# A change to a kernel

A Trainium2 kernel in raw Bass. Each change is traced through the code before it is run; then its result is given, and at the end why.

## The inputs

From the reference program:

~~~python
D_MODEL = 1024
BATCH = 1
SEQ = 256
DEPTH = 2
N_HEADS_A = 8
HEAD_DIM_A = 64
KV_LATENT = 256
IDX_HEADS = 8
IDX_DIM = 64
TOPK_MAX = 256
Q_BLOCK = 128
SSM_D_INNER = 1024
SSM_HEADS = 16
SSM_HEAD_DIM = SSM_D_INNER // SSM_HEADS
SSM_GROUPS = 2
SSM_STATE = 128
SSM_CONV = 4
SSM_CHUNK = 128
SC_WIDTH = D_MODEL
SC_CONV = 3
D_FF = -(-8 * D_MODEL // (3 * 256)) * 256
EPS = 1e-6
A_SIZES = (N_HEADS_A * HEAD_DIM_A, KV_LATENT, IDX_HEADS * IDX_DIM, IDX_DIM, IDX_HEADS)
B_SIZES = (SSM_D_INNER, SSM_D_INNER + 2 * SSM_GROUPS * SSM_STATE, SSM_HEADS)
D_IN_EVEN = sum(A_SIZES) + sum(B_SIZES)
D_OUT_EVEN = N_HEADS_A * HEAD_DIM_A + SSM_D_INNER
DEPTH_2 = 1
NORM_EPS = 1e-6
HG_HEADS = 4
HG_KDIM = 128
HG_VDIM = 128
HG_CHUNK = 64
HG_WIDTH = HG_HEADS * HG_KDIM
ATT_GROUPS = ((128, 1), (512, 4), (2048, 16))
ATT_N_GROUPS = 3
ATT_HEADS_PER_GROUP = 4
ATT_HEAD_DIM = 64
ATT_BLOCK = 128
ATT_WIDTH = ATT_N_GROUPS * ATT_HEADS_PER_GROUP * ATT_HEAD_DIM
PEER_HEADS = 8
def setup_inputs(seed=0):
    out = dict(first_inputs(seed))
    for name, value in second_inputs(seed + 1).items():
        if name != "x":
            out[name + "_2"] = value
    return out
def setup_inputs(seed=0):
    import zlib
    import numpy as np
    out = dict(_drawn_inputs(seed))
    spreads = {}
    factors = {'l0_kv_norm': 4.246,
     'l1_ffn_norm': 2.712,
     'norm1_g_2': 2.761,
     'hg_norm_g_2': 13.186,
     'hg_lb_logits_2': 43.493,
     'q_norm_g_2': 6.319,
     'k_norm_g_2': 25.147,
     'norm2_g_2': 24.288}
    for name, (base, spread) in spreads.items():
        noise = np.random.default_rng([zlib.crc32(name.encode()), seed]).standard_normal(out[name].shape)
        drawn = base * np.exp(spread * noise) if base else spread * noise
        out[name] = __import__('jax').numpy.asarray(drawn.astype(out[name].dtype))
    for name, factor in factors.items():
        out[name] = (out[name] * factor).astype(out[name].dtype)
    return out
~~~

## The kernel

This version passes the check below. Parts that the changes do not touch are left out, as marked.

~~~python
from contextlib import ExitStack
import concourse.bass as bass
import numpy as np
from concourse import mybir
ALU = mybir.AluOpType
ACT = mybir.ActivationFunctionType
AX = mybir.AxisListType
F32 = mybir.dt.float32
F32R = mybir.dt.float32r
U32 = mybir.dt.uint32
P = 128
S = 256
NT = S // P
# ... lines 14 to 31 left out
PEER_H, PEER_K, NKEYS = 8, 16, 128
GATED = 48
EARLY = NKEYS - GATED
BUILD_ITERS = 4
BUILD_UNITS = GATED // BUILD_ITERS
BUILD_GROUPS = S // (4 * BUILD_ITERS)
# ... lines 38 to 49 left out
NVEC = _n
ROW = {}
_n = 0
for _name, _w in (("kv_norm", KV), ("A_log", SSM_H), ("dt_bias", SSM_H), ("D", SSM_H)):
    ROW[_name] = (_n, _n + _w)
    _n += _w
NROW = _n
LATE_SCALE = (0, 1, 2, 3, 5, 6)
SUMS_BEFORE = {1: 0, 2: 1, 3: 2, 5: 3, 6: 5}
SCALED_SUMS = (1, 2, 3)
NTH = {0: 0, 1: 1, 2: 2, 3: 3, 6: 4}
class Phase:
    def __init__(self, name, iters, units, first):
        assert iters == 1 or units % SLOTS == 0
        self.name, self.iters, self.units, self.first = name, iters, units, first
def pipeline_phases(name, n, m, up):
    iters = (n - 1) // m
    left = n - iters * m
    return [(f"{name}_head", 1, up), (f"{name}_loop", iters, m * (up + 1)),
            (f"{name}_tail", 1, (left - 1) * (up + 1) + 1)]
def stream_phases():
    out = [("l0_index", 1, 8),
           ("l0_feature", 1, 16),
           ("l0_z", 1, KC),
           ("l0_out", 1, 12)]
    out += pipeline_phases("ffn0", FC, 4, 2)
    out += pipeline_phases("sc", KC, 2, 3)
    out += pipeline_phases("ffn1", FC, 4, 2)
    out += [("l2_token", 1, KC + 2),
            ("l2_mix", 1, 24),
# ... lines 80 to 86 stand in the diff
        phases[name] = Phase(name, iters, units, first)
        first += iters * units
    return phases, first
PHASES, NUNITS = stream_phases()
def loop_turns(n, m, q):
    return len(range(q, n, m))
def bank_turns():
    out = []
    def norm(n):
        out.extend((f"hT{n}_{j}", (4, 6, 5, 7)[j], 1) for j in range(4))
    def attention(name, n, logit_banks, at, pt, o):
        for i in range(n + 2):
            if i < n:
                for b in range(logit_banks[i]):
                    out.append((f"{name}_s{i}_{b}", at[i % len(at)] + b, 1))
            if 1 <= i <= n:
                for b in range(logit_banks[i - 1]):
                    out.append((f"{name}_pT{i - 1}_{b}", pt + b, 1))
            if i >= 2:
                out.append((f"{name}_o{i - 2}", o[i % len(o)], 1))
    norm(0)
    out += [("rb0", 7, 1), ("idx0", 0, 1), ("idx1", 1, 1), ("idx2", 2, 1), ("ckv0", 3, 1), ("ckv1", 4, 1)]
    out += [("small", 5, 1), ("q0", 6, 1), ("q1", 7, 1)]
    out += [("il0", 0, 1), ("il1", 1, 1), ("il2", 2, 1), ("il3", 5, 1)]
    out += [("cT", 3, 1), ("KT0", 4, 1), ("KT1", 3, 1), ("il4", 0, 1), ("il5", 1, 1), ("V0", 4, 1), ("V1", 3, 1)]
    for i in range(NT * H_A):
        out += [(f"dsa_s{i}", 0, 1), (f"dsa_pT{i}", 4, 1)]
    out += [("dsa_o0", 5, 1), ("dsa_o1", 5, 1)]
    out += [("x0", 6, 6), ("x1", 7, 6)]
    out += [("acs", 1, 1), ("BT", 2, 1), ("cb", 3, 1), ("ab0", 3, 1), ("xsT0", 1, 1), ("xsT2", 2, 1)]
# ... lines 117 to 147 left out
    out += [(f"early{q}", 4 + q, EARLY // 4) for q in range(4)]
    out += [("sel0", 0, 1), ("sel1", 1, 1), ("iota", 1, 1)]
    out += [(f"G{q}", (0, 2, 3, 7)[q], S // 16) for q in range(4)]
    out += [(f"build{q}", 4 + q, GATED // 3) for q in range(3)]
    out += [(f"acc6_{k}", k, 1) for k in range(4)]
    return out
ANNOUNCED_ELSEWHERE = ("idx", "ckv", "q0", "q1", "x0", "x1", "z_", "acc", "ffn0_", "sc_", "ffn1_", "tok", "mix",
                       "gates", "pq", "early", "build", "iota")
def count_turns():
    used, full, at = [0] * 8, [0] * 8, {}
    for name, bank, iters in bank_turns():
        at[name] = (bank, used[bank], full[bank])
        used[bank] += iters
        if not name.startswith(ANNOUNCED_ELSEWHERE):
            full[bank] += iters
    return at
TURNS = count_turns()
def build(nc, stream, x, vec, row, row2, kv_w, br_w, key_w, spill, out):
# ... lines 166 to 170 left out
    with ctx:
# ... lines 172 to 195 left out
        mx8 = sb("mx8", [P, 8])
        A_hi, A_lo = sb("A_hi", [P, 2, S], F32R), sb("A_lo", [P, 2, S], F32R)
# ... lines 198 to 203 left out
        selT = sb("selT", [P, 3, S])
# ... lines 205 to 281 left out
        SEL = c.take(NT * 3 * P, "p (n w c) -> p n w c", n=NT, w=3)
        iota16 = c.take(16)
        assert c.at <= GATED * S
        G = arena[:, 0:NKEYS * S].rearrange("p (i t) -> p i t", t=S)
# ... lines 286 to 304 left out
        def ev(name):
            if name not in events:
                events[name] = sem(name)
            return events[name]
        def number(phase, e, i=0, k=1, more=0):
            p = PHASES[phase]
            return k * (p.first + e) + more if isinstance(i, int) and i == 0 else \
                i * (k * p.units) + (k * (p.first + e) + more)
        def slot(phase, e):
            return (PHASES[phase].first + e) % SLOTS
        def turn_of(phase, e, i=0, more=0):
            p = PHASES[phase]
            return (p.first + e) // SLOTS + more if isinstance(i, int) and i == 0 else \
                i * (p.units // SLOTS) + ((p.first + e) // SLOTS + more)
        def unit_in(phase, e, i=0):
# ... lines 320 to 324 left out
        def unit_used(phase, e, i=0):
            return halves_used, number(phase, e, i, 2, 2)
        def half_slot(phase, e, k):
            return (2 * (PHASES[phase].first + e) + k) % HSLOTS
        def before_turn(name, i=0):
            bank, n, _ = TURNS[name]
            return bank_free[bank], i + n
        def fills(name):
            return bank_full[TURNS[name][0]], 1
        def full(name, i=0):
            bank, _, n = TURNS[name]
            return bank_full[bank], i + (n + 1)
        def frees(name):
            return bank_free[TURNS[name][0]], 1
        def read_out(name, i=0):
            bank, n, _ = TURNS[name]
            return bank_free[bank], i + (n + 1)
        def bank(name):
            return psum[TURNS[name][0]]
        def chunk(j):
            return G[:, j, :] if isinstance(j, int) else G[:, bass.ds(j, 1), :].rearrange("p i t -> p (i t)")
# ... lines 346 to 349 left out
        class Chain:
# ... lines 351 to 358 left out
            def leave(self, iters):
                assert self.n - self.start == self.per, (self.n - self.start, self.per)
                self.n += self.per * (iters - 1)
                self.i = 0
        def over_chunks(eng, name, chunks, m, up, body, chain=None, per=0, second=None):
            iters = (chunks - 1) // m
            body(f"{name}_head", 0, 0, 0, 0, 0)
            with eng.Fori(0, iters) as i:
# ... lines 367 to 372 left out
                if chain:
                    chain.leave(iters)
            for n, j in enumerate(range(iters * m + 1, chunks)):
# ... lines 376 to 378 left out
            if second:
                second(f"{name}_tail", PHASES[f"{name}_tail"].units - 1, 0)
# ... lines 381 to 391 left out
        def _(sp):
# ... lines 393 to 401 left out
            for p in PHASES.values():
                if p.iters == 1:
# ... lines 404 to 410 left out
                elif p.name == "peer_build":
                    for n in range(GATED):
                        i, e = n // BUILD_UNITS, n % BUILD_UNITS
# ... lines 414 to 418 left out
                    for n in range(GATED - SPILL_LAG, GATED):
                        spill_late.append(n)
                elif p.name == "peer_rest":
                    for b in range(STAGED):
                        sp.wait_ge(ev(f"spilled{b}"), 16 * (GATED // STAGED))
                    sp.wait_ge(*full("G3", S // 16 - 1))
                    for n in range(GATED):
# ... lines 426 to 432 left out
                        elif n > SLOTS and n - SLOTS + BACK - 1 < GATED:
                            sp.wait_ge(ev("reweighed"), n - SLOTS)
                            back_one(n - SLOTS + BACK - 1)
                elif p.name == "peer_late":
                    for n in range(EARLY):
# ... lines 438 to 443 left out
                else:
                    with sp.Fori(0, p.iters) as i:
# ... lines 446 to 457 left out
        def _(pool):
# ... lines 459 to 476 left out
            nc.gpsimd.iota(iota128[:], [[1, P]], 0, 0,
# ... lines 478 to 485 left out
            for p in PHASES.values():
                if p.name in ("peer_late", "peer_rest"):
                    continue
                if p.iters == 1:
                    for e in range(p.units):
                        split_unit(p.name, e)
                else:
                    with pool.Fori(0, p.iters) as i:
# ... lines 494 to 504 left out
        def _(pe):
            mm = nc.tensor.matmul
            def transposes(name, blocks):
                pe.wait_ge(*before_turn(name))
                for q, v in enumerate(blocks):
                    last = nc.tensor.transpose(bank(name)[:, q * P:(q + 1) * P], v, ident[:])
                last.then_inc(*fills(name))
# ... lines 512 to 523 left out
            def passes(dst, w, x, start, stop, swap=False):
                for n, (a, b) in enumerate(((w[0], x[0]), (w[1], x[0]), (w[0], x[1]))):
# ... lines 526 to 532 left out
            def feature(dst, phase, e, i=0, after=None, between=None):
                for half in range(2):
                    pe.wait_ge(*half_split(phase, e, i, half))
                    for c in range(4):
                        k = 4 * half + c
                        if after is not None and k % 2 == 0:
                            pe.wait_ge(*read_out(f"hT{after}_{k // 2}"))
# ... lines 540 to 558 left out
            def rows_product(n, phase, e, lhs, first, final, i=0, after=None, opens=False):
                for h in range(2):
                    pe.wait_ge(*half_split(phase, e, i, h))
                    if after is not None:
                        pe.wait_ge(*read_out(after))
# ... lines 564 to 573 left out
            def attention_step(name, i, n, logits, values):
                if i < n:
                    for bk, parts in enumerate(logits(i)):
# ... lines 577 to 595 left out
            def mixer0():
# ... lines 597 to 608 left out
                def index_logits(j):
# ... lines 610 to 612 left out
                    for n, h in enumerate(heads):
# ... lines 614 to 769 left out
                def output(k):
                    lhs = (A_hi[:, k, :], A_lo[:, k, :]) if k < 2 else chunk_of_h(k % 8)
                    after = f"oT{k // 2}" if k < 4 else f"yT{(k - 4) // 2}"
                    rows_product("acc0", "l0_out", k, lhs, k == 0, k == 11, 0, after, k == 0)
# ... lines 774 to 805 left out
            def gated(n, name, chunks, m, nup, up, down):
                iters = (chunks - 1) // m
                up(f"{name}_head", 0, 0, 0, 0)
                spread_scale(n)
                with pe.Fori(0, iters) as i:
# ... lines 811 to 815 left out
                for j in range(iters * m, chunks):
# ... lines 817 to 821 left out
            def ffn(n, name):
# ... lines 823 to 827 left out
                def down(phase, e, q, turn, i, final=False):
                    pe.wait_ge(ev(f"{name}_act"), turn * 4 + (q + 1))
                    rows_product(f"acc{n}", phase, e, (A_hi[:, q % 2, :], A_lo[:, q % 2, :]), False, final, i)
                gated(n, name, FC, 4, 2, up, down)
            def short_conv():
# ... lines 833 to 839 left out
                def down(phase, e, q, turn, i, final=False):
                    pe.wait_ge(ev("sc_act"), turn * 2 + (q + 1))
                    rows_product("acc2", phase, e, (A_hi[:, q % 2, :], A_lo[:, q % 2, :]), False, final, i)
# ... lines 843 to 993 left out
                                      YBT[:, k, :], start=(k == 0), stop=(k == 1))
                    last.then_inc(*fills(f"brb{j}"))
                    if j == 0:
                        for k in range(4):
                            pe.wait_ge(*before_turn(f"acc5_{k}"))
                    if j >= 2:
                        out_rows(j - 2)
                out_rows(2)
                out_rows(3)
            def experts():
                for i in range(2):
                    for q in range(2):
                        pe.wait_ge(*before_turn(f"pq{q}", i))
                        for e in range(2):
                            feature(bank(f"pq{q}")[:, e * S:(e + 1) * S], "peer_q", 2 * q + e, i,
                                    6 if i == q == e == 0 else None)
                spread_scale(6)
                for q in range(2):
                    pe.wait_ge(*read_out(f"pq{q}", 1))
                pe.wait_ge(ev("keys_loaded"), 16)
                for j in range(8):
                    t, h0, half = j // 4, 4 * (j % 4 // 2), slice(64 * (j % 2), 64 * (j % 2) + 64)
                    pe.wait_ge(*before_turn(f"ps{j}"))
                    for n in range(4):
                        h = h0 + n
                        last = mm(bank(f"ps{j}")[:, n * P:(n + 1) * P], QP[half, h, t * P:(t + 1) * P],
                                  keys[half, h * P:(h + 1) * P], start=True, stop=True)
                    last.then_inc(*fills(f"ps{j}"))
                for phase, at in (("peer_early0", 0), ("peer_early1", PHASES["peer_early0"].iters)):
                    with pe.Fori(0, PHASES[phase].iters) as i:
# ... lines 1024 to 1033 stand in the diff
                    pe.wait_ge(ev("one_hot"), i * BUILD_GROUPS + (g + 1))
                    for n in range(4):
                        last = mm(bank(name)[:, n * P:(n + 1) * P], OH1[:, g % 2, n, :], OH2[:, g % 2, n, :],
                                  start=True, stop=True)
                    last.then_inc(*fills(name))
# ... lines 1039 to 1046 stand in the diff
                for phase, at in (("peer_late", 0), ("peer_rest", EARLY)):
                    with pe.Fori(0, PHASES[phase].iters) as i:
                        for q in range(4):
                            pe.wait_ge(ev("late_act"), i * 4 + (at + q + 1))
                            rows_product("acc6", phase, q, (A_hi[:, q % 2, :], A_lo[:, q % 2, :]), False, False, i)
            norm(0)
            mixer0()
            norm(1)
            ffn(1, "ffn0")
            norm(2)
            short_conv()
            norm(3)
            ffn(3, "ffn1")
            norm(5)
            mixer2()
            norm(6)
            experts()
        @block.scalar
        def _(act):
            A = nc.scalar.activation
            chain = Chain(act, scalar_chain)
            def round_unit(phase, e, i=0, halves=range(2)):
                act.wait_ge(*unit_in(phase, e, i))
                for k in halves:
                    if not isinstance(i, int) or 2 * (PHASES[phase].first + e) + k >= HSLOTS:
                        act.wait_ge(halves_used, number(phase, e, i, 2, k + 1 - HSLOTS))
                    A(w_hi[:, half_slot(phase, e, k), :], ring[:, slot(phase, e), k * HALF:(k + 1) * HALF],
                      ACT.Copy).then_inc(rounded, 1)
            def follow(phase, e, i=0, halves=range(2)):
                at = PHASES[phase].first + e + AHEAD + (i * PHASES[phase].units if isinstance(i, int) else 0)
                if at < NUNITS:
                    round_unit(phase, e + AHEAD, i, halves)
# ... lines 1079 to 1081 left out
            def high(n, gain, parts=range(4)):
                for j in parts:
                    act.wait_ge(*full(f"hT{n}_{j}"))
                    A(h_hi[:, 2 * j, :], bank(f"hT{n}_{j}")[:, 0:S], ACT.Copy, scale=vcol(gain, 2 * j))
                    A(h_hi[:, 2 * j + 1, :], bank(f"hT{n}_{j}")[:, S:2 * S], ACT.Copy,
# ... lines 1087 to 1106 left out
            def attention_step(name, i, lg, pt, widths):
# ... lines 1108 to 1112 left out
                if 1 <= i <= n:
                    w = widths[i - 1]
                    for bk in range((w + 511) // 512):
                        act.wait_ge(*full(f"{name}_pT{i - 1}_{bk}"))
                        w1 = min(512, w - 512 * bk)
                        A(pt[:, (i - 1) % 2, 512 * bk:512 * bk + w1], bank(f"{name}_pT{i - 1}_{bk}")[:, 0:w1],
                          ACT.Copy).then_inc(*frees(f"{name}_pT{i - 1}_{bk}"))
            def mixer0():
# ... lines 1121 to 1123 left out
                def index_queries(j):
                    act.wait_ge(*unit_used("l0_index", 2 * j + 1))
                    A(F0[:, 2 * j - 1:2 * j + 1, :], bank(f"idx{j}")[:].rearrange("p (c t) -> p c t", t=S),
                      ACT.Copy).then_inc(*frees(f"idx{j}"))
                def queries(j):
                    act.wait_ge(*unit_used("l0_feature", 2 * j + 1))
                    A(F0[:, 5 + 2 * j:7 + 2 * j, :], bank(f"q{j}")[:].rearrange("p (c t) -> p c t", t=S),
                      ACT.Copy).then_inc(*frees(f"q{j}"))
# ... lines 1132 to 1162 left out
                A(CT.rearrange("p c t -> p (c t)"), bank("cT")[:], ACT.Copy).then_inc(*frees("cT"))
                A(dts[:, 224:256], dts[:, 192:224], ACT.Ln, bias=ones[:, 0:1]).then_inc(ev("dt_log"), 1)
                for m in range(2):
                    act.wait_ge(*full(f"KT{m}"))
                    A(KT[:, 2 * m:2 * m + 2, :], bank(f"KT{m}")[:].rearrange("p (c t) -> p c t", t=S),
                      ACT.Copy).then_inc(*frees(f"KT{m}"))
                relu(4)
                relu(5)
                for t in range(NT):
                    act.wait_ge(*full(f"V{t}"))
                    A(V0[:, t, :], bank(f"V{t}")[:], ACT.Copy).then_inc(*frees(f"V{t}"))
                def attend(i):
                    if i >= 1 and i <= NT * H_A:
                        w = P * ((i - 1) // H_A + 1)
                        act.wait_ge(*full(f"dsa_pT{i - 1}"))
                        A(PT0[:, (i - 1) % 2, 0:w], bank(f"dsa_pT{i - 1}")[:, 0:w],
                          ACT.Copy).then_inc(*frees(f"dsa_pT{i - 1}"))
# ... lines 1180 to 1192 left out
                for u in range(12):
# ... lines 1194 to 1208 left out
                    if u == 6:
                        act.wait_ge(*full("BT"))
                        A(BT, bank("BT")[:, 0:2 * P], ACT.Copy).then_inc(*frees("BT"))
                decay(1)
                conv_silu(2)
                for k in range(KC):
# ... lines 1215 to 1221 left out
                    if k == 4:
                        act.wait_ge(*full("st0"))
                        A(PREV[:, 0, :], bank("st0")[:], ACT.Copy).then_inc(*frees("st0"))
                        decay(3)
                    if k == 5:
                        act.wait_ge(*full("st1"))
                        A(PREV[:, 1, :], bank("st1")[:], ACT.Copy).then_inc(*frees("st1"))
                        act.wait_ge(*full("oT0"))
                        A(A_hi[:], bank("oT0")[:].rearrange("p (c t) -> p c t", t=S), ACT.Copy).then_inc(ev("oT_high"), 1)
# ... lines 1231 to 1251 left out
                def turned(j):
                    act.wait_ge(*full(f"yT{j}"))
                    for c in range(2):
                        ins = A(h_hi[:, (4 + 2 * j + c) % 8, :], bank(f"yT{j}")[:, c * S:(c + 1) * S], ACT.Copy,
# ... lines 1256 to 1260 left out
                A(h_hi[:, 2:4, :], bank("oT1")[:].rearrange("p (c t) -> p c t", t=S), ACT.Copy).then_inc(ev("oT_high"), 1)
# ... lines 1262 to 1286 left out
            def short_conv():
                def body(phase, e, q, turn, i, j):
# ... lines 1289 to 1293 left out
                    A(SCG[:, q, 1, :], bank(f"sc_gate{q}")[:, 0:S], ACT.Copy).then_inc(*frees(f"sc_gate{q}"))
                    follow(phase, e + 2, i)
                over_chunks(act, "sc", KC, 2, 3, body, second=follow)
            def mixer2():
# ... lines 1298 to 1300 left out
                for k in range(4):
                    act.wait_ge(*unit_used("l2_token", KC - 1))
                    A(VT[:, k // 2, (k % 2) * 512:(k % 2 + 1) * 512], bank(f"tok_{k}")[:],
                      ACT.Copy, scale=stat[:, 6 + k // 2:7 + k // 2]).then_inc(*frees(f"tok_{k}"))
# ... lines 1305 to 1307 left out
                for t in range(NT):
                    A(VT[:, t, 1024:1280], bank(f"tok{4 + t}")[:, 0:256], ACT.Copy,
# ... lines 1310 to 1313 left out
                for p in range(12):
# ... lines 1315 to 1329 left out
                    elif p < 10:
                        A(to, v, ACT.Copy)
# ... lines 1332 to 1353 left out
                    if p == 8:
                        for j in range(2):
                            act.wait_ge(*full(f"ksT{j}"))
                            A(KST[:, 4 * j:4 * j + 4, :], bank(f"ksT{j}")[:].rearrange("p (n f) -> p n f", f=P),
                              ACT.Copy).then_inc(*frees(f"ksT{j}"))
# ... lines 1359 to 1361 left out
                for p in range(8):
                    follow("l2_gates", 2 * p)
                    follow("l2_gates", 2 * p + 1)
                    if p < 2:
                        act.wait_ge(*full(f"ho{p}"))
                        A(HT[:, p * 512:(p + 1) * 512], bank(f"ho{p}")[:], ACT.Square)
                        A(HG[:, p * 512:(p + 1) * 512], bank(f"ho{p}")[:], ACT.Copy).then_inc(*frees(f"ho{p}"))
                    if p == 4:
                        act.wait_ge(ev("hss_ms"), 2)
                        A(HT, HT, ACT.Sqrt).then_inc(ev("hss_rms"), 1)
                    attention_step("dil", p, LG1, PT1, DIL_WIDTHS)
                attention_step("dil", NT * 4, LG1, PT1, DIL_WIDTHS)
                act.wait_ge(*full("ybT"))
                A(YBT.rearrange("p c t -> p (c t)"), bank("ybT")[:], ACT.Copy).then_inc(*frees("ybT"))
                for p in range(2):
                    act.wait_ge(*read_out(f"gates{p}", 3))
                for j in range(4):
                    A(F2[:, 24 + 2 * j:26 + 2 * j, :], F2[:, 24 + 2 * j:26 + 2 * j, :], ACT.Sigmoid)
                    A(F2[:, 32 + 2 * j:34 + 2 * j, :], F2[:, 32 + 2 * j:34 + 2 * j, :],
                      ACT.Sigmoid).then_inc(ev("gate_sig"), 1)
                for e in range(8):
                    follow("l2_out", e)
            def experts():
                for i in range(2):
                    for q in range(2):
                        follow("peer_q", 2 * q, i)
                        if i == q == 0:
                            root(6)
                        act.wait_ge(*unit_used("peer_q", 2 * q + 1, i))
                        A(QP[:, bass.ds(i * 4 + 2 * q, 2), :], bank(f"pq{q}")[:].rearrange("p (c t) -> p c t", t=S),
                          ACT.Copy).then_inc(*frees(f"pq{q}"))
                        follow("peer_q", 2 * q + 1, i)
                for j in range(8):
                    act.wait_ge(*full(f"ps{j}"))
# ... lines 1396 to 1431 stand in the diff
                    A(A_hi[:, (q + 1) % 2, :], chunk(i * 4 + (GATED + q + 1)), ACT.Copy).then_inc(ev("late_high"), 1)
                    follow("peer_late", q, i)
                def rest_step(q, i):
                    act.wait_ge(*unit_used("peer_rest", q - 1, i))
                    act.wait_ge(ev("reweighed"), i * 4 + (q + 2))
                    A(A_hi[:, (q + 1) % 2, :], chunk(i * 4 + (q + 1)), ACT.Copy).then_inc(ev("late_high"), 1)
                    follow("peer_rest", q, i)
                with act.Fori(0, late - 1) as i:
                    for q in range(4):
                        late_step(q, i)
                for q in range(3):
                    late_step(q, late - 1)
                act.wait_ge(*unit_used("peer_late", 2, late - 1))
                act.wait_ge(ev("reweighed"), 1)
                A(A_hi[:, 0, :], chunk(0), ACT.Copy).then_inc(ev("late_high"), 1)
                follow("peer_late", 3, late - 1)
                with act.Fori(0, rest - 1) as i:
                    for q in range(4):
                        rest_step(q, i)
                for q in range(3):
                    rest_step(q, rest - 1)
            act.dma_start(vecs[:], vec).then_inc(ev("vecs_loaded"), 16)
            act.wait_ge(ev("ident_made"), 1)
            chain(A(att[:, 0:1], ones[:, 0:1], ACT.Sqrt))
            act.wait_ge(ev("vecs_loaded"), 16)
            high(0, "attn_norm", (0,))
            round_unit("l0_index", 0, 0, (0,))
            high(0, "attn_norm", (1,))
            round_unit("l0_index", 0, 0, (1,))
            high(0, "attn_norm", (2, 3))
# ... lines 1462 to 1476 left out
        def _(dve):
# ... lines 1478 to 1511 left out
            def norm_late(n, gain, nth):
# ... lines 1513 to 1528 left out
                V.memset(mx8[:], 0.0).then_inc(*frees(f"rb{n}"))
# ... lines 1530 to 1541 left out
            def attention_step(name, i, lg, widths, parts, output):
                n = len(widths)
                if i < n:
                    if i >= 2:
                        dve.wait_ge(*full(f"{name}_pT{i - 2}_{(widths[i - 2] + 511) // 512 - 1}"))
                    for bk, segments in enumerate(parts(i)):
# ... lines 1548 to 1563 left out
            def mixer0():
# ... lines 1565 to 1589 left out
                def scores(t):
                    w = (t + 1) * P
                    for j, (t1, heads, name) in enumerate(INDEX_BANKS):
# ... lines 1593 to 1595 left out
                        for n, h in enumerate(heads):
# ... lines 1597 to 1608 left out
                def choose(t, times):
                    w = (t + 1) * P
                    for _ in range(times):
                        chain(V.max(mx8[:], SC[:, t, 0:w]))
                        chain(V.match_replace(SC[:, t, 0:w], mx8[:], SC[:, t, 0:w], MARK))
# ... lines 1614 to 1696 left out
                def gate(n):
# ... lines 1698 to 1702 left out
                    else:
                        dve.wait_ge(ev("z_gate"), t + 1)
                        V.tensor_tensor(y_of(n), y_of(n), bank(f"z_{n}")[:], ALU.mult).then_inc(ev("y_gated"), 1)
                        V.memset(mx8[:, 4 * t:4 * t + 4], 0.0).then_inc(*frees(f"z_{n}"))
# ... lines 1707 to 1717 left out
                def low_attended(j):
                    high, low = ((A_hi[:], A_lo[:]), (h_hi[:, 2:4, :], h_lo[:, 2:4, :]))[j]
# ... lines 1720 to 1799 left out
            def split_product(q, event):
                chain(V.tensor_copy(A_hi[:, q % 2, :], PR[:, q % 2, :]))
                V.tensor_tensor(A_lo[:, q % 2, :], PR[:, q % 2, :], A_hi[:, q % 2, :].bitcast(F32),
                                ALU.subtract).then_inc(ev(event), 1)
            def ffn(n, name):
# ... lines 1805 to 1814 left out
                add_to_residual(n, f"{name}_tail", PHASES[f"{name}_tail"].units - 1)
            def short_conv():
# ... lines 1817 to 1833 left out
                add_to_residual(2, "sc_tail", PHASES["sc_tail"].units - 1)
            def mixer2():
# ... lines 1836 to 1854 left out
                V.memset(mx8[:], 0.0).then_inc(*frees("rb5"))
# ... lines 1856 to 1948 left out
                                        ALU.mult, ALU.add).then_inc(*frees(f"hss{i - 2}"))
                        dve.wait_ge(*read_out(f"hss{i - 2}"))
                        dve.sem_inc(ev("hss_ms"), 1)
                    if i == 5:
                        dve.wait_ge(ev("hss_rms"), 1)
                        chain(V.reciprocal(HT, HT))
                        chain(V.tensor_tensor(HG, HG, HT, ALU.mult))
                        dve.wait_ge(ev("mix_silu"), 2)
                        V.scalar_tensor_tensor(h4(YA), h4(HG), vcol("hg_norm"), F2[:, 20:24, :], ALU.mult,
                                               ALU.mult).then_inc(ev("ya_ready"), 1)
                mg = MG.rearrange("p (c t) -> p c t", t=S)
                for j in range(4):
                    c2 = slice(2 * j, 2 * j + 2)
                    b2 = lambda n: bank(n)[:].rearrange("p (c t) -> p c t", t=S)
                    dve.wait_ge(ev("gate_sig"), j + 1)
                    dve.wait_ge(*full(f"bra{j}"))
                    V.tensor_tensor(mg[:, c2, :], b2(f"bra{j}"), F2[:, 24 + 2 * j:26 + 2 * j, :],
                                    ALU.mult).then_inc(*frees(f"bra{j}"))
                    dve.wait_ge(*full(f"brb{j}"))
                    V.tensor_tensor(F2[:, 32 + 2 * j:34 + 2 * j, :], b2(f"brb{j}"), F2[:, 32 + 2 * j:34 + 2 * j, :],
                                    ALU.mult).then_inc(*frees(f"brb{j}"))
                    dve.wait_ge(*read_out(f"bra{j}"))
                    dve.wait_ge(*read_out(f"brb{j}"))
                    chain(V.tensor_tensor(mg[:, c2, :], mg[:, c2, :], F2[:, 32 + 2 * j:34 + 2 * j, :], ALU.add))
                    chain(V.tensor_copy(h_hi[:, c2, :], mg[:, c2, :]))
                    V.tensor_tensor(h_lo[:, c2, :], mg[:, c2, :], h_hi[:, c2, :].bitcast(F32),
                                    ALU.subtract).then_inc(ev("merged"), 1)
                add_to_residual(5, "l2_out", 7)
            def experts():
                chain(V.tensor_copy(iota16, iota128[:, 0:16]))
# ... lines 1979 to 1985 stand in the diff
                        emitted.append(u)
                for t in range(NT):
                    for h in range(PEER_H):
                        for k in range(2):
                            dve.wait_ge(*read_out(f"ps{4 * t + 2 * (h // 4) + k}"))
                            s, v = PS[:, t, h, k, :], T16[:, t, h, k, :]
                            at = ((t * PEER_H + h) * 2 + k) * 16
                            idx = I16[:, at:at + 16].bitcast(U32)
                            chain(V.max(v[:, 0:8], s))
                            chain(V.max_index(idx[:, 0:8], v[:, 0:8], s))
                            chain(V.match_replace(PW, v[:, 0:8], s, MARK))
                            chain(V.max(v[:, 8:16], PW))
                            chain(V.max_index(idx[:, 8:16], v[:, 8:16], PW))
                            scaled_early(1)
                        chain(V.tensor_tensor(CAND.rearrange("p (i j) -> p i j", i=16),
                                              T16[:, t, h, 0, :].unsqueeze(2).broadcast_to([P, 16, 16]),
                                              T16[:, t, h, 1, :].unsqueeze(1).broadcast_to([P, 16, 16]), ALU.add))
                        v, idx = TS[:, t, h, :], PU[:, t, h * 16:(h + 1) * 16].bitcast(U32)
                        chain(V.max(v[:, 0:8], CAND))
                        chain(V.max_index(idx[:, 0:8], v[:, 0:8], CAND))
                        scaled_early(1)
# ... lines 2007 to 2013 stand in the diff
                                    ALU.subtract).then_inc(ev("top_diff"), 1)
                    half = slice(t * 256, (t + 1) * 256)
                    chain(V.tensor_copy(IF[:, t, :, :, :].rearrange("p h k c -> p (h k c)"),
                                        I16[:, half].bitcast(U32)))
                    chain(V.tensor_scalar(PU2[:, 0, :].bitcast(U32), PU[:, t, :].bitcast(U32), 4, None,
                                          ALU.logical_shift_right))
                    chain(V.tensor_scalar(PU2[:, 1, :].bitcast(U32), PU[:, t, :].bitcast(U32), 15, None,
                                          ALU.bitwise_and))
                    chain(V.tensor_copy(PF.rearrange("p k f -> p (k f)"),
                                        PU2.rearrange("p k f -> p (k f)").bitcast(U32)))
# ... lines 2024 to 2034 stand in the diff
                    chain(V.reciprocal(PF[:, 1, 0:PEER_H], PF[:, 0, 0:PEER_H]))
                    V.tensor_tensor(SEL[:, t, 2, :].rearrange("p (h c) -> p h c", h=PEER_H), TS[:, t, :, :],
# ... lines 2037 to 2043 stand in the diff
                chain(V.tensor_copy(iota, iota128[:]))
                def one_hots(n):
                    if n >= 2:
                        dve.wait_ge(*full(f"G{(n - 2) % 4}", (n - 2) // 4))
                    for k in range(4):
                        tok = 4 * n + k
                        V.tensor_scalar(OH1[:, n % 2, k, :], iota, selT[:, 0, tok:tok + 1],
                                        selT[:, 2, tok:tok + 1], ALU.is_equal, ALU.mult)
                    second = selT[:, 1, 4 * n:4 * n + 4]
                    V.tensor_tensor(OH2[:, n % 2, :, :], iota.unsqueeze(1).broadcast_to([P, 4, P]),
                                    second.unsqueeze(2).broadcast_to([P, 4, P]),
                                    ALU.is_equal).then_inc(ev("one_hot"), 1)
                def weigh(n):
                    name = f"G{n % 4}"
                    dve.wait_ge(*full(name, n // 4))
                    dve.wait_ge(ev("gates_copied"), n + 1)
                    a4 = G[:, GATED:NKEYS, 4 * n:4 * n + 4].rearrange("p k t -> p t k")
                    V.tensor_tensor(a4, a4, bank(name)[:].rearrange("p (t k) -> p t k", t=4)[:, :, GATED:NKEYS],
# ... lines 2062 to 2083 stand in the diff
                    for k in range(2):
                        hs = half_slot(phase, e, k)
                        dve.wait_ge(*half_rounded(phase, e, i, k))
                        V.tensor_tensor(w_lo[:, hs, :], ring[:, slot(phase, e), k * HALF:(k + 1) * HALF],
                                        w_hi[:, hs, :].bitcast(F32), ALU.subtract) \
                            .then_inc(split[slot(phase, e)] if k else first_split, 1)
                def low(q, j, c):
                    dve.wait_ge(ev("late_high"), c + 1)
                    V.tensor_tensor(A_lo[:, q % 2, :], chunk(j), A_hi[:, q % 2, :].bitcast(F32),
                                    ALU.subtract).then_inc(ev("late_act"), 1)
                def reweigh(c):
                    b = back[:, c % BACK, :]
                    dve.wait_ge(ev(f"back{c % BACK}_in"), 16 * (c // BACK + 1))
                    V.tensor_tensor(G[:, c, :], G[:, c, :], b, ALU.mult).then_inc(ev("reweighed"), 1)
# ... lines 2098 to 2107 stand in the diff
                        low(q + 1, i * 4 + (GATED + q + 1), i * 4 + (q + 1))
                        split_unit("peer_late", q + 2, i)
                for q in range(4):
                    n = EARLY - 4 + q
                    if q < 3:
                        low(q + 1, GATED + n + 1, n + 1)
                    else:
                        low(0, 0, EARLY)
                    if q < 2:
                        reweigh(q)
                        split_unit("peer_late", q + 2, late - 1)
                    else:
                        split_unit("peer_rest", q - 2)
                for n in range(GATED):
                    if n + 1 < GATED:
                        low(n + 1, n + 1, EARLY + n + 1)
                    if n + 2 < GATED:
                        reweigh(n + 2)
                        split_unit("peer_rest", (n + 2) % 4, (n + 2) // 4)
                add_to_residual(6, "peer_rest", 3, rest - 1)
            dve.wait_ge(ev("vecs_loaded"), 16)
            final = vecs[:, VEC["final_norm"][0]:VEC["final_norm"][1]]
            chain(V.tensor_tensor(final, final, vecs[:, VEC["norm1"][0]:VEC["norm1"][1]], ALU.mult))
            norm_late(0, "attn_norm", 1)
            mixer0()
            norm_late(1, "ffn0_norm", 2)
            ffn(1, "ffn0")
            norm_late(2, "conv_norm", 3)
            short_conv()
            norm_late(3, "ffn1_norm", 4)
            ffn(3, "ffn1")
# ... lines 2139 to 2159 left out
def _layout(a):
# ... lines 2161 to 2177 left out
    stream = np.concatenate([
# ... lines 2179 to 2187 left out
        pu[GATED:], pu[:GATED], pv[GATED:], pv[:GATED]])
# ... lines 2189 to 2201 left out
def kernel(**inputs):
# ... lines 2203 to 2208 left out
    spill = nc.dram_tensor("spill", (GATED, P, S), F32, kind="Internal").ap()
# ... lines 2210 to 2213 left out
~~~

## The check

Each version is built for the chip and then run in the instruction-level simulator with its race detector on. The run must end, and the outputs must be finite and agree with the reference within bounds. A version can fail by a data race, a semaphore race, a deadlock, NaN or inf, wrong values, a read of memory that it has not written, or a refusal by the build. The simulator fills memory that was never written with NaN and refuses most reads of bytes that still belong to an earlier tile.

## Change 1, to the kernel above

~~~diff
--- before.py
+++ after.py
@@ -80,7 +80,7 @@
             ("l2_gates", 1, 16),
             ("l2_out", 1, 8),
             ("peer_q", 2, 4)]
-    out += [("peer_early0", EARLY // 4 - 4, 4), ("peer_early1", 4, 4), ("peer_build", BUILD_ITERS, BUILD_UNITS),
+    out += [("peer_early0", EARLY // 4 - 2, 4), ("peer_early1", 2, 4), ("peer_build", BUILD_ITERS, BUILD_UNITS),
             ("peer_late", EARLY // 4, 4), ("peer_rest", GATED // 4, 4)]
     phases, first = {}, 0
     for name, iters, units in out:
@@ -1024,10 +1024,11 @@
                         for q in range(4):
                             pe.wait_ge(*before_turn(f"early{q}", i + at))
                             feature(bank(f"early{q}")[:, 0:S], phase, q, i)
-                for t in range(NT):
-                    pe.wait_ge(ev("chosen"), t + 1)
-                    pe.wait_ge(*before_turn(f"sel{t}"))
-                    transposes(f"sel{t}", [SEL[:, t, w, :] for w in range(3)])
+                    if at == 0:
+                        for t in range(NT):
+                            pe.wait_ge(ev("chosen"), t + 1)
+                            pe.wait_ge(*before_turn(f"sel{t}"))
+                            transposes(f"sel{t}", [SEL[:, t, w, :] for w in range(3)])
                 def scatter(g, i):
                     name, turn = f"G{g % 4}", i * (BUILD_GROUPS // 4) + g // 4
                     pe.wait_ge(*before_turn(name, turn))
@@ -1039,8 +1040,8 @@
                 with pe.Fori(0, BUILD_ITERS) as i:
                     for g in range(BUILD_GROUPS):
                         scatter(g, i)
-                        if g % 4 < 3:
-                            e = 3 * (g // 4) + g % 4
+                        if g % 4:
+                            e = 3 * (g // 4) + g % 4 - 1
                             pe.wait_ge(*before_turn(f"build{e % 3}", i * (BUILD_UNITS // 3) + e // 3))
                             feature(bank(f"build{e % 3}")[:, 0:S], "peer_build", e, i)
                 open_sums(6)
@@ -1396,36 +1397,43 @@
                     h0 = 4 * (j % 4 // 2)
                     A(PS[:, j // 4, h0:h0 + 4, j % 2, :], bank(f"ps{j}")[:].rearrange("p (h c) -> p h c", c=NKEYS),
                       ACT.Copy).then_inc(*frees(f"ps{j}"))
-                for phase, at in (("peer_early0", GATED), ("peer_early1", GATED + 4 * PHASES["peer_early0"].iters)):
-                    with act.Fori(0, PHASES[phase].iters) as i:
-                        for q in range(4):
-                            follow(phase, q, i)
-                            act.wait_ge(*read_out(f"early{q}", i + (at - GATED) // 4))
-                            A(chunk(i * 4 + (at + q)), chunk(i * 4 + (at + q)), ACT.Gelu)
-                    if phase == "peer_early0":
-                        for t in range(NT):
+                def activated(u):
+                    act.wait_ge(*read_out(f"early{u % 4}", u // 4))
+                    A(chunk(GATED + u), chunk(GATED + u), ACT.Gelu)
+                before_last = 4 * PHASES["peer_early0"].iters
+                for u in range(EARLY):
+                    phase, at = ("peer_early0", u) if u < before_last else ("peer_early1", u - before_last)
+                    follow(phase, at % 4, at // 4)
+                    if u >= 1:
+                        activated(u - 1)
+                    for t, after in enumerate((before_last // 2, before_last - 8)):
+                        if u == after:
                             act.wait_ge(ev("top_diff"), t + 1)
                             A(TS[:, t, :, :], TS[:, t, :, :], ACT.Exp,
                               scale=stat[:, 6 + t:7 + t]).then_inc(ev("top_exp"), 1)
-                for t in range(NT):
-                    act.wait_ge(*full(f"sel{t}"))
-                    A(selT[:, :, t * P:(t + 1) * P], bank(f"sel{t}")[:, 0:3 * P].rearrange("p (w t) -> p w t", w=3),
-                      ACT.Copy).then_inc(*frees(f"sel{t}"))
+                    if u == before_last:
+                        for t in range(NT):
+                            act.wait_ge(*full(f"sel{t}"))
+                            A(selT[:, :, t * P:(t + 1) * P],
+                              bank(f"sel{t}")[:, 0:3 * P].rearrange("p (w t) -> p w t", w=3),
+                              ACT.Copy).then_inc(*frees(f"sel{t}"))
+                activated(EARLY - 1)
                 for n in range(BUILD_ITERS * BUILD_GROUPS):
                     i, g = n // BUILD_GROUPS, n % BUILD_GROUPS
                     act.wait_ge(*full(f"G{n % 4}", n // 4))
                     A(G[:, 0:GATED, 4 * n:4 * n + 4].rearrange("p k t -> p t k"),
                       bank(f"G{n % 4}")[:].rearrange("p (t k) -> p t k", t=4)[:, :, 0:GATED],
                       ACT.Copy).then_inc(ev("gates_copied"), 1)
-                    if g % 4 < 3:
-                        e = 3 * (g // 4) + g % 4
+                    if g % 4:
+                        e = 3 * (g // 4) + g % 4 - 1
                         c = i * BUILD_UNITS + e
                         follow("peer_build", e, i)
+                        if c == GATED - 1:
+                            for q in range(4):
+                                act.wait_ge(*read_out(f"G{q}", S // 16 - 1))
+                            A(A_hi[:, 0, :], G[:, GATED, :], ACT.Copy).then_inc(ev("late_high"), 1)
                         act.wait_ge(*read_out(f"build{c % 3}", c // 3))
                         A(stage[:, c % STAGED, :], stage[:, c % STAGED, :], ACT.Gelu).then_inc(ev("staged"), 1)
-                for q in range(4):
-                    act.wait_ge(*read_out(f"G{q}", S // 16 - 1))
-                A(A_hi[:, 0, :], G[:, GATED, :], ACT.Copy).then_inc(ev("late_high"), 1)
                 late, rest = PHASES["peer_late"].iters, PHASES["peer_rest"].iters
                 def late_step(q, i):
                     act.wait_ge(*unit_used("peer_late", q - 1, i))
@@ -1979,7 +1987,7 @@
                 emitted = []
                 def scaled_early(n):
                     for u in range(len(emitted), min(len(emitted) + n, EARLY)):
-                        phase, at = ("peer_early0", 0) if u < EARLY - 16 else ("peer_early1", EARLY - 16)
+                        phase, at = ("peer_early0", 0) if u < EARLY - 8 else ("peer_early1", EARLY - 8)
                         dve.wait_ge(*unit_used(phase, u % 4, (u - at) // 4))
                         V.tensor_tensor(chunk(GATED + u), RB6[:], bank(f"early{u % 4}")[:, 0:S],
                                         ALU.mult).then_inc(*frees(f"early{u % 4}"))
@@ -2007,7 +2015,6 @@
                         chain(V.match_replace(CW, v[:, 0:8], CAND, MARK))
                         chain(V.max(v[:, 8:16], CW))
                         chain(V.max_index(idx[:, 8:16], v[:, 8:16], CW))
-                        scaled_early(1)
                     chain(V.tensor_copy(SEL[:, t, 2, 0:PEER_H], TS[:, t, :, 0]))
                     V.tensor_tensor(TS[:, t, :, :], TS[:, t, :, :],
                                     SEL[:, t, 2, 0:PEER_H].unsqueeze(2).broadcast_to([P, PEER_H, 16]),
@@ -2024,11 +2031,13 @@
                     for k in range(2):
                         chain(V.tensor_tensor(EQ, PF[:, k, :].unsqueeze(2).broadcast_to([P, 128, 16]),
                                               iota16.unsqueeze(1).broadcast_to([P, 128, 16]), ALU.is_equal))
+                        scaled_early(1)
                         e4 = EQ.rearrange("p (h c) a -> p h c a", h=PEER_H)
                         chain(V.tensor_tensor(e4, e4, IF[:, t, :, k, :].unsqueeze(2).broadcast_to([P, PEER_H, 16, 16]),
                                               ALU.mult))
                         scaled_early(1)
                         chain(V.tensor_reduce(SEL[:, t, k, :], EQ, AX.X, ALU.add))
+                        scaled_early(1)
                 for t in range(NT):
                     dve.wait_ge(ev("top_exp"), t + 1)
                     chain(V.tensor_reduce(PF[:, 0, 0:PEER_H], TS[:, t, :, :], AX.X, ALU.add))
@@ -2037,7 +2046,7 @@
                                     PF[:, 1, 0:PEER_H].unsqueeze(2).broadcast_to([P, PEER_H, 16]),
                                     ALU.mult).then_inc(ev("chosen"), 1)
                     dve.wait_ge(ev("chosen"), t + 1)
-                scaled_early(EARLY)
+                scaled_early(EARLY - 8 - len(emitted))
                 for t in range(NT):
                     dve.wait_ge(*read_out(f"sel{t}"))
                 iota = bank("iota")[:, 0:P]
@@ -2062,22 +2071,25 @@
                                     ALU.mult).then_inc(*frees(name))
                 def scaled_hid(n):
                     i, g = n // BUILD_GROUPS, n % BUILD_GROUPS
-                    if g % 4 < 3:
-                        e = 3 * (g // 4) + g % 4
+                    if g % 4:
+                        e = 3 * (g // 4) + g % 4 - 1
                         c = i * BUILD_UNITS + e
                         dve.wait_ge(*unit_used("peer_build", e, i))
                         if c >= STAGED:
                             dve.wait_ge(ev(f"spilled{c % STAGED}"), 16 * (c // STAGED))
                         V.tensor_tensor(stage[:, c % STAGED, :], RB6[:], bank(f"build{c % 3}")[:, 0:S],
                                         ALU.mult).then_inc(*frees(f"build{c % 3}"))
-                for n in range(S // 4):
+                one_hots(0)
+                one_hots(1)
+                scaled_early(8)
+                for n in range(2, S // 4):
                     one_hots(n)
-                    if n >= 2:
-                        weigh(n - 2)
-                        scaled_hid(n - 2)
-                for n in range(S // 4 - 2, S // 4):
-                    weigh(n)
-                    scaled_hid(n)
+                    weigh(n - 2)
+                    scaled_hid(n - 2)
+                V.memset(mx8[:], 0.0).then_inc(*frees("iota"))
+                weigh(S // 4 - 2)
+                scaled_hid(S // 4 - 2)
+                weigh(S // 4 - 1)
                 for q in range(4):
                     dve.wait_ge(*read_out(f"G{q}", S // 16 - 1))
                 def split_unit(phase, e, i=0):
@@ -2098,10 +2110,10 @@
                 last = PHASES["peer_build"].iters - 1
                 for k in range(2):
                     dve.wait_ge(*half_split("peer_build", BUILD_UNITS - 1, last, k))
-                V.memset(mx8[:], 0.0).then_inc(*frees("iota"))
                 late, rest = PHASES["peer_late"].iters, PHASES["peer_rest"].iters
                 split_unit("peer_late", 0)
                 low(0, GATED, 0)
+                scaled_hid(S // 4 - 1)
                 split_unit("peer_late", 1)
                 with dve.Fori(0, late - 1) as i:
                     for q in range(4):
~~~

### Trace

1. The hunks in order.
- Phases: peer_early0 goes from 16 to 18 trips and peer_early1 from 4 to 2, four units each.
- PE: the `sel0`/`sel1` transposes (banks 0 and 1) move between the two early loops. The build unit now goes with g % 4 in 1, 2, 3 instead of 0, 1, 2.
- ACT: the early Gelu loop is unrolled with a lag of one. The two `top_exp` Exps sit at u = `before_last // 2` and u = `before_last - 8`, the selT copies at u = `before_last`. The first `late_high` copy moves into the build loop.
- DVE `scaled_early`: the phase boundary moves to EARLY - 8.
- DVE: one `scaled_early(1)` is removed from the head loop.
- DVE: two `scaled_early(1)` are added to the k loop over EQ.
- DVE: `scaled_early(EARLY)` becomes `scaled_early(EARLY - 8 - len(emitted))`.
- DVE build: `one_hots(0)`, `one_hots(1)`, then the last eight early units. `iota` (bank 1) is freed earlier.
- DVE late: `scaled_hid(63)` moves after `low(0, GATED, 0)`.

2. Phase numbers. EARLY = 128 - 48 = 80. 18·4 + 2·4 = 80, so `first` of peer_build and of everything later is unchanged. In `scaled_early`, u = 71 maps to peer_early0, e = 3, i = 17, the last trip. u = 72 maps to peer_early1, e = 0, i = 0. On PE, `at` for early1 is 18, so `before_turn("early0", i + 18)` matches unit 72. The loop bounds agree.

3. ACT schedule. `before_last = 4 * PHASES["peer_early0"].iters` = 72. At each u the order is: `follow`, then `activated(u - 1)`, then the Exp if `u == after`. The Exps are at u = 36 for t = 0 and u = 64 for t = 1. `activated(v)` begins with `act.wait_ge(*read_out(f"early{v % 4}", v // 4))`. So before the Exp at u = 64 is issued, ACT has had to pass `activated(63)`, which waits for `early3` turn 15 to be read out.

4. Who frees the early banks? The increment `frees(f"early{u % 4}")` stands in `scaled_early` on DVE. Each call with argument 1 covers exactly one u, because the range runs from `len(emitted)` to `len(emitted) + 1` and `emitted.append(u)` follows. `activated(63)` therefore needs 64 emissions to have been made. The question is how many DVE makes before it depends on ACT.

5. DVE count per t after the change.
- Inner `for k in range(2)` in the head loop: one call, so 8·2 = 16.
- After the first `max_index(idx[:, 0:8], v[:, 0:8], CAND)`: one call per head, so 8. The former fourth call per head, after the second CAND `max_index`, is gone.
- Emissions at `top_diff` for t = 0: 24.
- EQ loop: calls after the is_equal, after the multiply and after the `tensor_reduce`, so 2·3 = 6.
- Total per t: 30. After t = 0 it is 30. At `top_diff` = 2 it is 54. After t = 1 it is 60, meaning u = 0..59.

As a cross-check, the code before made 8·4 + 2 = 34 per t, or 68. Its ACT ran 64 activations (16 trips) before the two Exps, and 64 ≤ 68. That constant agrees with the old layout.

6. What does DVE do after 60 emissions? The next lines are `for t in range(NT): dve.wait_ge(ev("top_exp"), t + 1)`. For t = 0 the wait for 1 is met if ACT passes u = 36. `activated(35)` needs 36 emissions, and the Exp after it needs `top_diff` ≥ 1. `top_diff` is at 1 after 24 emissions, and DVE reaches 36 without waiting on `top_exp`. So the first Exp is issued. For t = 1 the wait is for `top_exp` ≥ 2, which only the Exp at u = 64 can give. The next emissions come from `scaled_early(EARLY - 8 - len(emitted))` = `scaled_early(12)`, for u = 60..71, and that call stands after the whole t loop.

7. ACT near the same point. At u = 60 it does `activated(59)`, which is met by the 60th emission. At u = 61 it does `follow`, then `activated(60)`, which waits for `read_out("early0", 15)`. Unit 60 is the 61st emission, and DVE has not issued it. ACT cannot pass, so u = 62, 63 and 64 are never reached and the second Exp is never issued.

8. Can anything break the cycle? Another engine would have to increment the bank 4 free semaphore at that turn, or `top_exp`. In the printed lines the `early` turns are freed only in `scaled_early`, and `top_exp` is incremented only on the Exp in this loop. ACT's stream is sequential: the Trainium skill's PSUM page ("PSUM — Partial Sum Buffer") describes the ScalarE and VectorE queues as strict FIFO, so the Exp cannot overtake the wait before it. PE does not help either: for unit 64 it waits on `before_turn("early0", 16)`, which needs unit 60 to be freed. The cycle is DVE waiting for `top_exp` = 2, ACT waiting for unit 60's read-out, and unit 60's read-out queued behind the DVE wait. It depends on no timing.

9. Could a semaphore surplus let ACT's wait pass? `read_out` gives `i + (n + 1)` with n the bank's running count, which includes every earlier turn of bank 4. Turn 15 of `early0` needs exactly its own free. Nothing later in bank 4 (`build0`) is freed before it. This closes with no surplus.

10. The iota free. `V.memset(mx8[:], 0.0).then_inc(*frees("iota"))` follows `one_hots(63)`, `weigh(61)` and `scaled_hid(61)`. The next writer of bank 1 is acc6_1, opened by PE after `scatter`, whose last trip waits for `one_hot` = 64. That increment is on the last reader of iota, so the earlier free exposes no reader.

11. Build reindexing. PE, ACT and DVE all use `3 * (g // 4) + g % 4 - 1`. For g = 1, 2, 3 it gives e = 0, 1, 2, and for g = 15 it gives 11. BUILD_UNITS is 12, so the three agree. At c = 47 ACT waits for all the G read-outs before it reads `G[:, GATED, :]`. The DVE order is `scaled_hid(62)`, then `weigh(63)`, and ACT's wait at n = 63 needs `weigh(63)`. That comes before `low(0, GATED, 0)`, and `scaled_hid(63)` comes after it. ACT's build read-out wait for c = 47 comes after the `late_high` increment, so `low` is released first and there is no cycle here.

12. The sel move. PE waits for `chosen` = 2 after unit 71's feature. DVE then needs emissions only up to 72 before it waits on the selT read-out, and ACT's copies at u = 72 need `activated(71)`, the 72nd emission. That part would close if step 7 did not stop the run first.

13. Forecast. The cycle of steps 6 to 8 is met during the early phase on every schedule: DVE holds at 60 emissions while ACT needs 64 before the second Exp. No earlier race or refusal follows from the printed lines. The expected outcome is a deadlock.

Verdict before the run: it deadlocks (chance of passing: 3 in 100).

### Result

The version deadlocked.

~~~text
DeadlockException: Deadlock detected!
simulate(): machine quiescent with 10 timeline(s) still parked — deadlock:
  Core 0: DVE waits for ACT, ACT waits for DVE.
  The program has branches, so an instruction said to be still to come may never run.
  Core 0: DVE is stuck at I-13052 (TensorReduce, kernel.py:2043): top_exp (Sem220) is 1 and must be >= 2. ACT I-10167 (Activation, kernel.py:1412) would add 1, but comes 14 instructions after I-10144, where ACT is stuck.
  Core 0: ACT is stuck at I-10144 (Activation, kernel.py:1402): bank4_free (Sem123) is 70 and must be >= 71. DVE I-13059 (TensorTensor, kernel.py:1992) would add 1, but comes 4 instructions after I-13052, where DVE is stuck; 20 more instructions would add to it.
  Core 0: PL is stuck at I-2154 (TensorTensor, kernel.py:483): halves_rounded (Sem108) is 676 and must be >= 677. ACT I-10147 (Activation, kernel.py:1074) would add 1, but comes 2 instructions after I-10144, where ACT is stuck; 159 more instructions would add to it.
  Core 0: SP is stuck at I-14386 (FusedRegOps, just before kernel.py:448): unit_of_slot2_split (Sem106) is 84 and must be >= 85. PL I-2158 (T
~~~

## Trying a fix

Steps 5 to 8 found this: DVE waits for `top_exp` >= 2 after 60 emissions, while ACT waits for `bank4_free` >= 71, the 61st, before its second Exp at u = 64. That Exp must sit at u <= 60; moving it keeps DVE's new emission layout.

~~~diff
--- before.py
+++ after.py
@@ -1407,5 +1407,5 @@
                     if u >= 1:
                         activated(u - 1)
-                    for t, after in enumerate((before_last // 2, before_last - 8)):
+                    for t, after in enumerate((before_last // 2, before_last - 12)):
                         if u == after:
                             act.wait_ge(ev("top_diff"), t + 1)
~~~

The second Exp now follows `activated(59)`, which needs exactly the 60 emissions that DVE makes before `top_exp`. DVE reaches `top_diff` = 2 at 54 emissions, so no new cycle forms. The margin is zero, but the count is fixed. The remaining risk is a fault hidden behind the deadlock: the moved `sel` transposes, `one_hots` before the last eight early units, or `scaled_hid(63)` waiting on a spill in left-out lines. The traced orders close, so a pass is likely. Chance of passing: 88 in 100.

The patched version passed the check.

The pass confirms that placing the second Exp at u = 60 breaks the cycle, and that the moved `sel` transposes and `scaled_hid(63)` hold in the simulator; the patched version was not run on a chip. It cures the fault with no added wait and gives up no part of the change. The margin is zero: one call fewer on DVE before the `top_exp` waits brings the deadlock back. Issuing the twelve units of `scaled_early(EARLY - 8 - len(emitted))` before those waits would be another place to mend; no run tested it.

## Why change 1 failed

While one engine waits for another, the other can get from it only what it issued before that wait. The Exp at u needs u emissions from DVE, so with 60 of them before the `top_exp` waits u may be at most 60. The version before made 34 calls per t, 68 in all, against 64 activations before the Exps.

A chip would hang too (not run): the waits are in the program and the skill's PSUM page makes both queues strict FIFO.

The trace in hindsight. The forecast was right, and steps 5 to 7 decided it; they hold. The doubt in step 8, whether something else could free the turn, is settled by the message, which names DVE I-13059 as the instruction that would add it. Steps 10 to 12 concern code beyond the stop; the patched version has those lines too, so its pass supports them in the simulator. Step 10 leans on the body of `open_sums`, which is left out.

To carry over. When calls that feed another engine are moved or dropped around a cross-engine wait, count the calls issued before that wait and compare with the number the other engine consumes before its own increment.
